# A change to a kernel

A Trainium2 kernel in Tile. Each change is traced through the code before it is run; then its result is given, and at the end why.

## The inputs

From the reference program:

~~~python
D_MODEL = 1024
BATCH = 1
SEQ = 512
DEPTH = 1
MEM_LEN = 256
MIX_WIDTH = D_MODEL
GDN_HEADS = 4
GDN_HEAD_DIM = 128
GDN_WIDTH = GDN_HEADS * GDN_HEAD_DIM
CFM_WIDTH = MIX_WIDTH - GDN_WIDTH
GDN_SHORT_CONV = 4
CHUNK = 64
CFM_KERNEL = 31
XATTN_HEADS = 4
XATTN_HEAD_DIM = D_MODEL // XATTN_HEADS
D_FF = 2816
FFN_CONV = 3
EPS = 1e-6
IN_COLS = 4 * GDN_WIDTH + 2 * GDN_HEADS + 2 * CFM_WIDTH
DEPTH_2 = 2
N_A_LAYERS = DEPTH_2 // 2
N_B_LAYERS = DEPTH_2 - N_A_LAYERS
RET_HEADS = 4
RET_QK_DIM = 256
RET_V_DIM = 512
RET_WIDTH = RET_HEADS * RET_V_DIM
RET_QK_WIDTH = RET_HEADS * RET_QK_DIM
RET_CHUNK = 128
ROPE_BASE = 10000.0
SB_HEADS = 8
SB_QK_DIM = 128
SB_V_DIM = 256
SB_QK_WIDTH = SB_HEADS * SB_QK_DIM
SB_WIDTH = SB_HEADS * SB_V_DIM
SB_BLOCK = 128
_drawn_inputs = setup_inputs
def setup_inputs(seed=0):
    out = dict(first_inputs(seed))
    for name, value in second_inputs(seed + 1).items():
        if name != "x":
            out[name + "_2"] = value
    return out
def setup_inputs(seed=0):
    import zlib
    import numpy as np
    out = dict(_drawn_inputs(seed))
    spreads = {}
    factors = {'cfm_ln_b': 3.114,
     'ffn_conv_b': 2.749,
     'ret_norm_post_2': 5.823,
     'kv_norm_2': 6.609,
     'sb_norm_pre_2': 6.175,
     'sb_norm_post_2': 6.991}
    for name, (base, spread) in spreads.items():
        noise = np.random.default_rng([zlib.crc32(name.encode()), seed]).standard_normal(out[name].shape)
        drawn = base * np.exp(spread * noise) if base else spread * noise
        out[name] = __import__('jax').numpy.asarray(drawn.astype(out[name].dtype))
    for name, factor in factors.items():
        out[name] = (out[name] * factor).astype(out[name].dtype)
    return out
~~~

## The kernel

This version passes the check below. Parts that the changes do not touch are left out, as marked.

~~~python
import math
from collections import deque
from contextlib import ExitStack
import numpy as np
import concourse.bass as bass
import concourse.tile as tile
from concourse import mybir
F32 = mybir.dt.float32
F32R = mybir.dt.float32r
I32 = mybir.dt.int32
AF = mybir.ActivationFunctionType
ALU = mybir.AluOpType
PSUM = bass.MemoryType.PSUM
P = 128
T = 512
NTB = 4
D = 1024
NKB = 8
EPS = 1e-6
MEM = 256
GH = 4
# ... lines 22 to 26 left out
for _n, _c in (("convw", 48), ("gnorm", 1), ("cfmw", 124), ("cfmb", 4), ("lng", 4), ("lnb", 4),
               ("fcw", 132), ("fcb", 44), ("kvn", 8), ("sbn", 8), ("alog", 4), ("dtb", 4),
               ("g0", 8), ("g2", 8), ("g4", 8), ("memg", 8), ("retg", 8)):
# ... lines 30 to 34 left out
for _n, _c in (("ident", 128), ("cum", 128), ("ones", 128), ("neg", 128), ("m1", 128), ("lvl", 6 * 64),
               ("sbn1", 128), ("sbb", 128)):
    _KCOLS[_n] = (_nk, _nk + _c)
    _nk += _c
NKC = _nk
def shape_constants():
    k = np.zeros((P, NKC), np.float32)
    i = np.arange(P)
    def put(n, a):
        k[:, _KCOLS[n][0]:_KCOLS[n][1]] = a
    put("ident", np.eye(P))
# ... lines 46 to 52 stand in the diff
        lv.append(((i[:, None] // s) % 2 == 1) & (i[:, None] // (2 * s) == m[None, :] // s))
    put("lvl", np.concatenate(lv, 1))
    put("sbn1", (i[None, :] >= i[:, None]))
    put("sbb", (i[None, :] < i[:, None]))
    half = 128
    inv = (np.float32(1.0) / (np.float32(10000.0) ** (np.arange(half, dtype=np.float32) / np.float32(half)))).astype(np.float32)
    ang = (np.arange(T, dtype=np.float32)[:, None] * inv[None, :]).astype(np.float32)
    rope = np.concatenate([np.cos(ang).T, np.sin(ang).T], 1).astype(np.float32)
    d = np.zeros((4, P, T), np.float32)
    tt = np.arange(T)
    for h in range(4):
        lg = math.log1p(-2.0 ** (-5 - h))
        diff = tt[None, :] - i[:, None]
        d[h] = np.where(diff >= 0, np.exp(lg * np.maximum(diff, 0)), 0.0) / 16.0
    return k, rope, d
def lay_a(w, starts):
    K = w.shape[0]
    return np.ascontiguousarray(np.stack(
        [w[:, s:s + P].reshape(K // P, P, P).transpose(1, 0, 2).reshape(P, K) for s in starts]))
def lay_b(w, order):
    return np.ascontiguousarray(np.stack(
        [w[kg * 256:kg * 256 + 256, c:c + 512].reshape(2, P, 512).transpose(1, 0, 2).reshape(P, 1024)
         for kg, c in order]))
def lay_all(inp):
    f = {n: np.asarray(a) for n, a in inp.items()}
    col = lambda v: v.reshape(-1, P).T
    w_in = f["w_in"][0]
# ... lines 80 to 85 left out
    cf = 2056
# ... lines 87 to 116 left out
    cols = {
# ... lines 118 to 128 left out
    o["kc"], o["rope"], o["rd"] = shape_constants()
    return {n: np.ascontiguousarray(a) for n, a in o.items()}
class Fill:
    def __init__(self):
        self.q = deque()
    def add(self, g):
        self.q.append(g)
    def take(self, us):
        while us > 0 and self.q:
            try:
                us -= next(self.q[0])
            except StopIteration:
                self.q.popleft()
    def drain(self):
        self.take(1e9)
def run(g):
    for _ in g:
        pass
def block_kernel(ctx, tc, i, out, upto=5):
    nc = tc.nc
    PE, ACT, DVE, GP = nc.tensor, nc.scalar, nc.vector, nc.gpsimd
    ctx.enter_context(tc.manual_schedule(engines={mybir.EngineType.PE}))
    const = ctx.enter_context(tc.tile_pool(name="const", bufs=1))
    wp = ctx.enter_context(tc.tile_pool(name="w", bufs=1))
    xp = ctx.enter_context(tc.tile_pool(name="x", bufs=1))
# ... lines 154 to 160 stand in the diff
        return U((P, n), F32R, name + "h"), U((P, n), F32R, name + "l")
    def H4(name):
        return up.tile([P, D], F32, tag="h", bufs=4, name=name)
    def ACC(name="acc"):
        return pp.tile([P, 512], F32, tag="acc", bufs=5, name=name)
# ... lines 166 to 178 stand in the diff
        return cols[:, a:b] if k is None else cols[:, a + k:a + k + 1]
    def K(n, a0=0, a1=None):
        a, b = _KCOLS[n]
        return kc[:, a + a0:(b if a1 is None else a + a1)]
    ident = K("ident")
    V = {}
    def f32(ap):
        return ap.bitcast(F32) if ap.dtype != F32 else ap
    def weight(src, name, view, scale=None):
        raw = wp.tile([P, 1024], F32, tag="raw", bufs=NRAW, name="raw_" + name)
        nc.sync.dma_start(raw, src)
        hi = wp.tile([P, 1024], F32R, tag="whi", bufs=NW, name="hi_" + name)
        lo = wp.tile([P, 1024], F32R, tag="wlo", bufs=NW, name="lo_" + name)
        if scale is None:
            ACT.copy(hi, raw)
            DVE.tensor_tensor(lo, raw, f32(hi), op=ALU.subtract)
        else:
            w = 1024 // len(scale)
            for k, s in enumerate(scale):
                q = slice(k * w, (k + 1) * w)
                ACT.activation(hi[:, q], raw[:, q], AF.Copy, scale=s)
                DVE.scalar_tensor_tensor(lo[:, q], raw[:, q], s, f32(hi[:, q]), op0=ALU.mult, op1=ALU.subtract)
        c = P if view == "a" else 512
        return (hi.rearrange("p (k c) -> p k c", c=c), lo.rearrange("p (k c) -> p k c", c=c))
    def split(src, hi, lo):
        ACT.copy(hi, src)
        DVE.tensor_tensor(lo, src, f32(hi), op=ALU.subtract)
    def mm3(ps, a, b, start, stop):
        PE.matmul(ps, a[0], b[0], start=start, stop=False)
        PE.matmul(ps, a[0], b[1], start=False, stop=False)
        PE.matmul(ps, a[1], b[0], start=False, stop=stop)
# ... lines 210 to 213 left out
    def dense_a(ps, w, x, cs=slice(None)):
        for k in range(NKB):
            mm3(ps[:, cs], kx(w, k), (x[0][:, k, cs], x[1][:, k, cs]), k == 0, k == NKB - 1)
            if k % 2:
                yield 1.3
    def dense_first(blocks, box, x):
        for hf in range(2):
            box["turn"](hf)
            for w, ps in blocks:
                run(dense_a(ps, w, x, slice(hf * 256, hf * 256 + 256)))
    def tokens_b(ps, wsrc, w0, nk, lhs, name, scale=None, kgs=None):
        for kg in (range(nk // 2) if kgs is None else kgs):
            w = weight(wsrc[w0 + kg], name, "b", None if scale is None else scale[2 * kg:2 * kg + 2])
            for tb in range(len(ps)):
                for k in range(2):
                    kk = 2 * kg + k
                    mm3(ps[tb], lhs(kk, tb), kx(w, k), kk == 0, kk == nk - 1)
                yield 1.3
    def xl(x):
        return lambda k, tb: (x[0][:, k, tb * P:(tb + 1) * P], x[1][:, k, tb * P:(tb + 1) * P])
    def rsqrt(x, n, a, b, name="rs", x1=None):
        v, hx, y, q = (col([P, n], name + "_" + c) for c in "vhyq")
# ... lines 236 to 242 stand in the diff
        for _ in range(3):
            if n == 1:
                DVE.tensor_scalar(q, y, y, hx, op0=ALU.mult, op1=ALU.mult)
            else:
                DVE.tensor_tensor(q, y, y, op=ALU.mult)
# ... lines 248 to 265 stand in the diff
            pt = AUX(name + "_pt").rearrange("p (k t) -> p k t", k=2)
            for q in range(2):
                for t in range(2):
                    PE.transpose(pt[:, q, t * P:(t + 1) * P],
                                 hs2[t][(kb + q) // 4][:, ((kb + q) % 4) * P:((kb + q) % 4 + 1) * P], ident)
            if gcol is None:
                d = (slice(None), slice(kb, kb + 2), slice(c0, c0 + 256))
                split(pt, x[0][d], x[1][d])
            else:
                for q in range(2):
                    d = (slice(None), kb + q, slice(c0, c0 + 256))
                    ACT.activation(x[0][d], pt[:, q, :], AF.Copy, scale=C(gcol, kb + q))
                    DVE.scalar_tensor_tensor(x[1][d], pt[:, q, :], C(gcol, kb + q), f32(x[0][d]),
                                             op0=ALU.mult, op1=ALU.subtract)
    def new_x(name, n=T):
        return (xp.tile([P, NKB, n], F32R, tag="xhi", name=name + "hi"),
                xp.tile([P, NKB, n], F32R, tag="xlo", name=name + "lo"))
    def gload(ap, name):
        g = [U(name=name + "a"), U(name=name + "b")]
        for k in range(2):
# ... lines 286 to 293 stand in the diff
            h = V["h"][tb]
            yg = []
            for k in range(2):
# ... lines 297 to 309 stand in the diff
        def turn(self, hf):
            if self.x is None:
                self.x = new_x(self.name)
            turn_pair([self.hs.pop(2 * hf), self.hs.pop(2 * hf + 1)], self.x, hf * 256, self.gcol, self.name)
    def first_blocks(bd, wsrc, names, scale=None):
        blocks = []
        bd.turn(0)
        for q, n in enumerate(names):
            blocks.append((weight(wsrc[q], n, "a", None if scale is None else scale[q]), ACC(n)))
            run(dense_a(blocks[-1][1], blocks[-1][0], bd.x, slice(0, 256)))
        bd.turn(1)
        for w, ps in blocks:
            run(dense_a(ps, w, bd.x, slice(256, 512)))
            yield ps
    def out_half_then_tok(wsrc, lhs, nk, bd, name, w0=0, ys=None, first=None):
        ps, g = first if first is not None else begin_half(wsrc, lhs, nk, name, w0)
        run(g)
        y0 = []
        for tb in range(NTB):
            if ys is None:
                y0.append(U(name=name + "ys"))
                ACT.copy(y0[tb], ps[tb])
            else:
                y0.append(ys[0][tb])
                DVE.tensor_tensor(y0[tb], y0[tb], ps[tb], op=ALU.add)
        ws = [weight(wsrc[w0 + nk // 2 + q], name + "v%d" % q, "b") for q in range(nk // 2)]
        for tb in range(NTB):
            p1 = ACC(name + "y1")
            for kk in range(nk):
                mm3(p1, lhs(kk, tb), kx(ws[kk // 2], kk % 2), kk == 0, kk == nk - 1)
            if ys is not None:
                DVE.tensor_tensor(ys[1][tb], ys[1][tb], p1, op=ALU.add)
                p1 = ys[1][tb]
            bd.post(tb, [y0[tb], p1])
    def begin_half(wsrc, lhs, nk, name, w0=0):
        ps = [ACC(name + "y0") for _ in range(NTB)]
# ... lines 346 to 374 stand in the diff
        pab = AUX("pab")
        for k in range(NKB):
# ... lines 377 to 384 stand in the diff
            pt = AUX("pabt", (P, 32))
            for c in range(4):
                PE.transpose(pt[:, c * 8:c * 8 + 8], sab[0:8, c * P:(c + 1) * P], ident[0:8, 0:8])
            ptv = pt.rearrange("p (c e) -> p c e", e=8)
            DVE.tensor_tensor(v16(AL), ptv[:, :, 0:4], bc4(C("dtb")), op=ALU.add)
            ACT.activation(v16(BE), ptv[:, :, 4:8], AF.Sigmoid)
            DVE.tensor_scalar(T0, AL, -1.0, None, op0=ALU.mult)
            DVE.tensor_tensor(T0, T0, AL, op=ALU.min)
            ACT.activation(T0, T0, AF.Exp)
            ea = col([P, 4], "ea")
            ACT.activation(ea, C("alog"), AF.Exp)
            DVE.tensor_scalar(T1, T0, 2.0, None, op0=ALU.add)
            DVE.reciprocal(T1, T1)
            DVE.tensor_tensor(T0, T0, T1, op=ALU.mult)
            DVE.tensor_tensor(T1, T0, T0, op=ALU.mult)
            DVE.tensor_scalar(T2, T1, 1.0 / 15, 1.0 / 13, op0=ALU.mult, op1=ALU.add)
            for n in (11, 9, 7, 5, 3, 1):
                DVE.tensor_tensor(T2, T2, T1, op=ALU.mult)
                DVE.tensor_scalar(T2, T2, 1.0 / n, None, op0=ALU.add)
            DVE.scalar_tensor_tensor(T2, T2, 2.0, T0, op0=ALU.mult, op1=ALU.mult)
            DVE.scalar_tensor_tensor(T2, AL, 0.0, T2, op0=ALU.max, op1=ALU.add)
            DVE.scalar_tensor_tensor(v16(G), v16(T2), -1.0, bc4(ea), op0=ALU.mult, op1=ALU.mult)
        def decay2():
            pg = AUX("pgc", (P, 32))
            PE.matmul(pg[:, 0:16], K("cum"), G, start=True, stop=True)
            PE.matmul(pg[:, 16:32], K("ones"), G, start=True, stop=True)
            DVE.tensor_copy(GC, pg[:, 0:16])
            DVE.tensor_tensor(KD, pg[:, 16:32], GC, op=ALU.subtract)
            ACT.activation(EGL, pg[:, 16:32], AF.Exp)
# ... lines 414 to 433 stand in the diff
            for d in range(1, 4):
                DVE.scalar_tensor_tensor(a[:, d:], ps[:, :T - d], C("convw", blk * 4 + 3 - d), a[:, d:],
# ... lines 436 to 466 stand in the diff
            return a[:, c * 4:c * 4 + 4].unsqueeze(2).broadcast_to((P, 4, n))
        def rows(src, c, name):
            pr = AUX(name)
# ... lines 470 to 507 stand in the diff
        half = lambda t, c: t[c // 2][:, (c % 2) * 512:(c % 2) * 512 + 512]
# ... lines 509 to 524 stand in the diff
            at = U(name="AT")
            DVE.tensor_tensor(at, pq, E[c], op=ALU.mult)
            AT[c], Um[c] = at, um
            F.take(2.5)
        for c in range(4):
            pm = AUX("mt")
            for hd in range(4):
                PE.transpose(hv(pm)[:, hd, :], hv(half(M, c))[:, hd, :], ident)
            ACT.copy(half(Ti, c), pm)
        for lv in range(6):
# ... lines 535 to 541 stand in the diff
                for q in range(2):
                    for hd in range(4):
                        PE.matmul(plv[:, q, hd, :], hv(Um[pr * 2 + q])[:, hd, :],
                                  even(hv(half(Ti, pr * 2 + q))[:, hd, :]), start=True, stop=True)
                xx = U(name="X")
# ... lines 547 to 553 stand in the diff
                for q in range(2):
                    for hd in range(4):
# ... lines 556 to 562 stand in the diff
                    PE.transpose(hv(pm)[:, hd, :], hv(half(Ti, c))[:, hd, :], ident)
                ACT.copy(half(M, c), pm)
        pre_ = {}
        def pre(c):
# ... lines 567 to 573 stand in the diff
            if c < 3:
                kd = U(name="kd")
                DVE.tensor_tensor(hv(kd), hv(pk), bch(KD, c), op=ALU.mult)
            pv = AUX("vt")
            for hd in range(4):
                PE.transpose(hv(pv)[:, hd, :], vh[hd][:, cs(c)], ident)
# ... lines 580 to 629 stand in the diff
                if c:
                    PE.matmul(hv(pvn)[:, hd, :], hv(wT)[:, hd, :], hv(S)[:, hd, :], start=False, stop=True)
            vn = U(name="vn")
            ACT.copy(vn, pvn)
            if pend:
                next(pend, None)
            F.take(1.5)
            if c < 3:
                pS = AUX("S")
                for hd in range(4):
                    PE.matmul(hv(pS)[:, hd, :], hv(kd)[:, hd, :], hv(vn)[:, hd, :], start=True, stop=True)
                Sn = U(name="S")
                if c:
                    DVE.tensor_tensor(hv(Sn), hv(S), bch(EGL, c), op=ALU.mult)
                    DVE.tensor_tensor(Sn, Sn, pS, op=ALU.add)
                else:
                    DVE.tensor_copy(Sn, pS)
            po = ACC("o")
            for hd in range(4):
                if c:
# ... lines 650 to 666 stand in the diff
                    PE.matmul(pc[:, c:c + 1], ca[b][:, c * P:(c + 1) * P], K("ones", 0, 1), start=b == 0, stop=b == 3)
            mu = col([P, 4], "lnmu")
            DVE.tensor_scalar(mu, pc, 1.0 / 512, None, op0=ALU.mult)
            yield 1
            pr = AUX("lnmr")
            for c in range(4):
                PE.transpose(pr[:, c * P:(c + 1) * P], mu[:, c:c + 1].broadcast_to((P, P)), ident)
            sqs = []
            for b in range(4):
                DVE.tensor_tensor(ca[b], ca[b], pr, op=ALU.subtract)
                sq = U(name="lnsq")
                ACT.activation(sq, ca[b], AF.Square)
                sqs.append(sq)
            yield 4
            pc = AUX("lnv", (P, 4))
            for c in range(4):
                for b in range(4):
                    PE.matmul(pc[:, c:c + 1], sqs[b][:, c * P:(c + 1) * P], K("ones", 0, 1), start=b == 0, stop=b == 3)
            r = rsqrt(pc, 4, 1.0 / 512, EPS, "ln")
            yield 3
            pr = AUX("lnr")
            for c in range(4):
                PE.transpose(pr[:, c * P:(c + 1) * P], r[:, c:c + 1].broadcast_to((P, P)), ident)
            for b in range(4):
                DVE.tensor_tensor(ca[b], ca[b], pr, op=ALU.mult)
                ACT.activation(ca[b], ca[b], AF.Silu, scale=C("lng", b), bias=C("lnb", b))
                o = UR("c")
# ... lines 694 to 727 stand in the diff
            ps = ACC("mk")
            for q in range(2):
                w = weight(i["xa_k"][b + q], "mk", "a")
                for us in dense_a(ps[:, q * MEM:(q + 1) * MEM], w, x):
                    yield us / 2
            split(ps, kh, kl)
            for q in range(2):
                kT.append((kh[:, q * MEM:(q + 1) * MEM], kl[:, q * MEM:(q + 1) * MEM]))
    def memory_v(x, v):
        for hf in range(2):
            ps = [ACC("mv") for _ in range(2)]
            yield from tokens_b(ps, i["xa_v"], hf * 4, 8, xl(x), "mv")
# ... lines 740 to 742 left out
    def stage2(bd, kT, v):
        q = {}
        oT = {}
# ... lines 746 to 748 left out
        def qblk(b):
            ps = ACC("xq")
            run(dense_a(ps, weight(i["xa_q"][b], "xq", "a"), bd.x))
# ... lines 752 to 783 left out
        def pv(hd):
            for e in range(2):
                po = AUX("xo")
# ... lines 787 to 792 left out
        for b, ps in enumerate(first_blocks(bd, i["xa_q"], ["xq"] * 4)):
# ... lines 794 to 809 left out
        F = Fill()
# ... lines 811 to 818 left out
    def stage3(bx, bd):
# ... lines 820 to 829 left out
        def glu(b, c0, c1):
            ACT.activation(c0, c0, AF.Silu)
            DVE.tensor_tensor(c0, c0, c1, op=ALU.mult)
            m[b] = UR("m")
            split(c0, *m[b])
# ... lines 835 to 842 left out
        for n, ps in enumerate(first_blocks(bx, i["f_up"], ["up"] * 4)):
# ... lines 844 to 862 left out
    def out_add(ys, wsrc, w0, lhs, bd, name, ws=None):
        if ws is None:
            ws = [weight(wsrc[w0 + q], name, "b") for q in range(4)]
        for tb in range(NTB):
# ... lines 867 to 881 left out
    def stage4(bx, bd):
# ... lines 883 to 897 left out
        def av(hd, v, sc, on):
            for tb in range(NTB):
                po = AUX("ro")
# ... lines 901 to 932 left out
        pend = None
        for hd in range(4):
# ... lines 935 to 942 left out
            else:
                o_, oT_ = on, []
                qk_heads(hd, lambda n: [turn(o_[k], oT_) for k in ((0, 1), (2, 3), (), ())[n]])
                pend = out_add(ys, i["r_out"], (hd - 1) * 4, lambda k, tb, oT_=oT_: kx(oT_[tb], k), None, "ro")
# ... lines 947 to 963 left out
            on = []
# ... lines 965 to 973 left out
            else:
# ... lines 975 to 977 left out
                oT = []
# ... lines 979 to 1010 left out
    def stage5(bx, bd):
# ... lines 1012 to 1017 left out
        pend = None
# ... lines 1019 to 1021 left out
        for p in range(4):
# ... lines 1023 to 1031 left out
            W, wts, sgs, oT = {}, {}, {}, []
# ... lines 1033 to 1062 left out
            def pv(hd):
                for e in range(2):
                    po = AUX("so")
# ... lines 1066 to 1084 left out
            for tb in range(NTB):
                v.append(UR("sv"))
# ... lines 1087 to 1096 left out
            pend = out_add(ys, i["s_out"], p * 4, lambda k, tb, oT=oT: cut(oT[k], tb * P, (tb + 1) * P),
                           bd if p == 3 else None, "so")
        run(pend)
    lhs, kT, v = stage1()
    b1 = Boundary(gload(i["norm_g"][1], "gp"), "g2", "x2", upto == 1)
    out_half_then_tok(i["w_out"], lhs, 8, b1, "wo")
    if upto < 2:
        return
    lhs, first = stage2(b1, kT, v)
    b2 = Boundary(gload(i["norm_g"][3], "gp"), "g4", "x3", upto == 2)
    out_half_then_tok(i["xa_o"], lhs, 8, b2, "xo", first=first)
    if upto < 3:
        return
    b3 = Boundary(gload(i["norm_g"][5], "gp"), "retg", "x4", upto == 3)
# ... lines 1111 to 1117 stand in the diff
    b5 = Boundary(gload(i["sb_post"][0], "gp"), None, "x6", True)
    stage5(b4, b5)
def kernel(**inputs):
    import concourse.bacc as _bacc
    from concourse.bass_utils import run_bass_kernel_spmd as _run
    nc = _bacc.Bacc("TRN2", target_bir_lowering=False, num_devices=1)
    arrays, args = {}, {}
    for name, a in lay_all(inputs).items():
        arrays[f"in_{name}_dram"] = a
        args[name] = nc.dram_tensor(f"in_{name}_dram", a.shape, mybir.dt.from_np(a.dtype), kind="ExternalInput").ap()
    out = nc.dram_tensor("out_0_dram", (T, D), F32, kind="ExternalOutput").ap()
# ... lines 1129 to 1131 left out
    return r.results[0]["out_0_dram"].reshape(1, T, D)
~~~

## The check

Each version is built for the chip and then run in the instruction-level simulator with its race detector on. The run must end, and the outputs must be finite and agree with the reference within bounds. A version can fail by a data race, a semaphore race, a deadlock, NaN or inf, wrong values, a read of memory that it has not written, or a refusal by the build. The simulator fills memory that was never written with NaN and refuses most reads of bytes that still belong to an earlier tile. Tile gives a tile its slot at its first write; tiles of one tag take their slots in the order in which the code first writes them, while other ready work may be reordered; a deadlock over slots is found when the kernel is built. The race detector takes semaphore waits and drains, with what follows from them, as order. Queue order serves between TensorE's matmuls and transposes, except in the row-tile case below; on another engine it does not order a compute instruction's write after an earlier compute instruction's read, whatever the distance. It also counts as data races, when nothing orders them, two engines on one PSUM bank and 32-partition quadrant, reads included; two matmuls from different row tiles of one tiling mode into one bank and quadrant; and two Pool instructions in which different Q7 cores both read or both write the same 16 partitions, the cores being counted from each operand's start partition. A wait on an engine's compute instruction covers its earlier compute instructions. Most reads of SBUF or PSUM bytes last written under another tensor's name are refused, padding included.

## Change 1, to the kernel above

~~~diff
--- before.py
+++ after.py
@@ -46,7 +46,7 @@
     put("cum", (i[:, None] <= i[None, :]))
     put("ones", 1.0)
     put("neg", np.where(i[None, :] >= i[:, None], 0.0, -1e30))
-    put("m1", (i[:, None] % 2 == 0) & (i[None, :] == i[:, None] + 1))
+    put("m1", -1.0 * ((i[:, None] % 2 == 0) & (i[None, :] == i[:, None] + 1)))
     m = np.arange(64)
     lv = []
     for s in (2, 4, 8, 16, 32, 64):
@@ -154,7 +154,8 @@
     up = ctx.enter_context(tc.tile_pool(name="u", bufs=1))
     sp = ctx.enter_context(tc.tile_pool(name="s", bufs=1))
     pp = ctx.enter_context(tc.tile_pool(name="ps", bufs=1, space=PSUM))
-    NU, NW, NRAW = 44, 6, 3
+    NU, NW, NRAW, FI = 44, 6, 3, 1
+    NC = {1: 40, 2: 16, 4: 16, 6: 4, 8: 8, 16: 4}
     def U(shape=(P, 512), dt=F32, name="u"):
         return up.tile(list(shape), dt, tag="u", bufs=NU, name=name)
     def UR(name, n=512):
@@ -166,13 +167,15 @@
     def AUX(name="aux", shape=(P, 512)):
         return pp.tile(list(shape), F32, tag="aux", bufs=3, name=name)
     def col(shape, name="c"):
-        return sp.tile(list(shape), F32, tag="c%d" % int(np.prod(shape[1:])), bufs=8, name=name)
+        return sp.tile(list(shape), F32, tag="c%d" % int(np.prod(shape[1:])), bufs=NC[int(np.prod(shape[1:]))], name=name)
     cols = const.tile([P, NCOL], F32, name="cols")
     kc = const.tile([P, NKC], F32, name="kc")
-    def load_h(eng):
+    eps = const.tile([P, 1], F32, name="eps")
+    GP.memset(eps, EPS)
+    def load_h(engs):
         h = [H4("h%d" % tb) for tb in range(NTB)]
         for tb in range(NTB):
-            eng.dma_start(h[tb], i["x"][tb * P:(tb + 1) * P, :])
+            engs[tb].dma_start(h[tb], i["x"][tb * P:(tb + 1) * P, :])
         return h
     def C(n, k=None):
         a, b = _COLS[n]
@@ -236,7 +239,10 @@
         if x1 is not None:
             DVE.tensor_tensor(q, x, x1, op=ALU.add)
             x = q
-        DVE.tensor_scalar(v, x, a, b, op0=ALU.mult, op1=ALU.add)
+        if isinstance(b, float):
+            DVE.tensor_scalar(v, x, a, b, op0=ALU.mult, op1=ALU.add)
+        else:
+            DVE.scalar_tensor_tensor(v, x, a, b, op0=ALU.mult, op1=ALU.add)
         DVE.tensor_scalar(hx, v, 0.5, None, op0=ALU.mult)
         DVE.tensor_scalar(y.bitcast(I32), v.bitcast(I32), 1, None, op0=ALU.logical_shift_right)
         DVE.tensor_scalar(y.bitcast(I32), y.bitcast(I32), -1, RSQRT_MAGIC_NEG, op0=ALU.mult, op1=ALU.add)
@@ -248,18 +254,32 @@
                 DVE.tensor_tensor(q, q, hx, op=ALU.mult)
             DVE.scalar_tensor_tensor(y, q, 1.5, y, op0=ALU.subtract, op1=ALU.mult)
         return y
+    def rsqrt_act(s, a, name):
+        y, m, q, r = (col([P, 1], name + "_" + c) for c in "ymqr")
+        ACT.activation(y, s, AF.Abs_reciprocal_sqrt, scale=a, bias=eps)
+        DVE.tensor_scalar(m, s, -0.5 * a, -0.5 * EPS, op0=ALU.mult, op1=ALU.add)
+        DVE.tensor_scalar(q, y, y, m, op0=ALU.mult, op1=ALU.mult)
+        DVE.scalar_tensor_tensor(r, q, 1.5, y, op0=ALU.add, op1=ALU.mult)
+        return r
     def halves(ap):
         return [ap[:, 0:512], ap[:, 512:1024]]
-    def sumsq_rsqrt(hv, name):
+    def sumsq_rsqrt(hv, name, act):
         s = [col([P, 1], name + "s%d" % k) for k in range(2)]
         for k in range(2):
             ACT.activation(U(name="junk"), hv[k], AF.Square, accum_out=s[k])
-        return rsqrt(s[0], 1, 1.0 / D, EPS, name, x1=s[1])
-    def normed(hv, name):
-        r = sumsq_rsqrt(hv, name)
+        if not act:
+            return rsqrt(s[0], 1, 1.0 / D, EPS, name, x1=s[1])
+        t = col([P, 1], name + "t")
+        DVE.tensor_tensor(t, s[0], s[1], op=ALU.add)
+        return rsqrt_act(t, 1.0 / D, name)
+    def normed(hv, name, act=True, eng=None):
+        r = sumsq_rsqrt(hv, name, act)
         hs = [U(name=name + "_hs") for _ in range(2)]
         for k in range(2):
-            ACT.activation(hs[k], hv[k], AF.Copy, scale=r)
+            if eng is None:
+                ACT.activation(hs[k], hv[k], AF.Copy, scale=r)
+            else:
+                eng.tensor_scalar(hs[k], hv[k], r, None, op0=ALU.mult)
         return hs
     def turn_pair(hs2, x, c0, gcol, name):
         for kb in range(0, NKB, 2):
@@ -286,8 +306,8 @@
             nc.sync.dma_start(g[k], ap[k * 512:(k + 1) * 512].partition_broadcast(P))
         return g
     class Boundary:
-        def __init__(self, g, gcol, name, last):
-            self.g, self.gcol, self.name, self.last = g, gcol, name, last
+        def __init__(self, g, gcol, name, last, act=True):
+            self.g, self.gcol, self.name, self.last, self.act = g, gcol, name, last, act
             self.hs = {}
             self.x = None
         def post(self, tb, y):
@@ -297,13 +317,13 @@
                 t = U(name="yg")
                 DVE.tensor_tensor(t, y[k], self.g[k], op=ALU.mult)
                 yg.append(t)
-            r = sumsq_rsqrt(y, self.name + "y")
+            r = sumsq_rsqrt(y, self.name + "y", self.act)
             for k, hh in enumerate(halves(h)):
                 DVE.scalar_tensor_tensor(hh, yg[k], r, hh, op0=ALU.mult, op1=ALU.add)
                 if self.last:
                     nc.sync.dma_start(out[tb * P:(tb + 1) * P, k * 512:(k + 1) * 512], hh)
             if not self.last:
-                self.hs[tb] = normed(halves(h), self.name)
+                self.hs[tb] = normed(halves(h), self.name, self.act)
         def __getitem__(self, k):
             assert k == "turn"
             return self.turn
@@ -346,29 +366,32 @@
         return ps, tokens_b(ps, wsrc, w0, nk, lhs, name + "w")
     def stage1():
         nc.sync.dma_start(kc[:, 0:P], i["kc"][:, 0:P])
-        V["h"] = load_h(nc.scalar)
-        nc.sync.dma_start(cols, i["cols"])
-        nc.sync.dma_start(kc[:, P:], i["kc"][:, P:])
+        nc.scalar.dma_start(cols, i["cols"])
+        V["h"] = load_h([nc.sync, nc.sync, nc.scalar, nc.scalar])
+        wab = U((P, 64), F32, "wab")
+        nc.scalar.dma_start(wab, i["w_ab"])
+        nc.scalar.dma_start(kc[:, P:], i["kc"][:, P:])
         bd = Boundary(None, "g0", "x1", False)
         for tb in range(NTB):
-            bd.hs[tb] = normed(halves(V["h"][tb]), "x1")
-        cf, ca = [], []
-        def glu(pa, pb):
-            b = len(cf)
+            bd.hs[tb] = normed(halves(V["h"][tb]), "x1", eng=DVE)
+        cf, ca = [None] * 4, [None] * 4
+        def glu(b, pa, pb):
             sg = U(name="cfs")
             ACT.activation(sg, pb, AF.Sigmoid)
             c = U(name="cfc")
             DVE.tensor_tensor(c, pa, sg, op=ALU.mult)
-            cf.append(c)
             a = U(name="cfacc")
             ACT.activation(a, c, AF.Identity, scale=C("cfmw", b * 31 + 30), bias=C("cfmb", b))
-            ca.append(a)
+            cf[b], ca[b] = c, a
         pss = list(first_blocks(bd, i["w_in"], ["cfa", "cfb"] * 2))
         x = bd.x
-        glu(pss[0], pss[1])
-        glu(pss[2], pss[3])
-        wab = U((P, 64), F32, "wab")
-        nc.sync.dma_start(wab, i["w_ab"])
+        glu(0, pss[0], pss[1])
+        glu(1, pss[2], pss[3])
+        def cfm_blk(b):
+            pa, pb = ACC("cfa"), ACC("cfb")
+            yield from dense_a(pa, weight(i["w_in"][2 * b], "cfa", "a"), x)
+            yield from dense_a(pb, weight(i["w_in"][2 * b + 1], "cfb", "a"), x)
+            glu(b, pa, pb)
         wh, wl = UR("wab", 64)
         split(wab, wh, wl)
         wv = [a.rearrange("p (k c) -> p k c", c=8) for a in (wh, wl)]
@@ -377,8 +400,8 @@
             mm3(pab[0:8, :], kx(wv, k), kx(x, k), k == 0, k == NKB - 1)
         sab = U(name="sab")
         ACT.copy(sab[0:8, :], pab[0:8, :])
-        gd = const.tile([P, 10, 16], F32, name="gd")
-        AL, BE, G, GC, BG, KD, EGL, T0, T1, T2 = (gd[:, k, :] for k in range(10))
+        gd = const.tile([P, 16, 16], F32, name="gd")
+        AL, BE, G, GC, BG, KD, EGL, T0, T1, T2, SSQ, QE, RK, LB, BR = (gd[:, k, :] for k in range(15))
         v16 = lambda a: a.rearrange("p (c h) -> p c h", h=4)
         bc4 = lambda a: a.unsqueeze(1).broadcast_to((P, 4, 4))
         def decay1():
@@ -414,20 +437,12 @@
             ACT.activation(KD, KD, AF.Exp)
             ACT.activation(BG, GC, AF.Exp)
             DVE.tensor_tensor(BG, BG, BE, op=ALU.mult)
-        wi = 4
-        for b in range(2):
-            pa, pb = ACC("cfa"), ACC("cfb")
-            run(dense_a(pa, weight(i["w_in"][wi], "cfa", "a"), x))
-            if b == 0:
-                decay1()
-            run(dense_a(pb, weight(i["w_in"][wi + 1], "cfb", "a"), x))
-            wi += 2
-            glu(pa, pb)
-            if b == 1:
-                decay2()
-        def conv4(e, hd, w):
+        wi = 8
+        raws = [[None] * GH for _ in range(3)]
+        qh, kh, vh = raws
+        def conv4(e, hd):
             ps = ACC("qkv")
-            yield from dense_a(ps, weight(i["w_in"][w], "qkv", "a"), x)
+            yield from dense_a(ps, weight(i["w_in"][wi + 3 * hd + e], "qkv", "a"), x)
             blk = e * 4 + hd
             a = U(name="qkva")
             ACT.activation(a, ps, AF.Copy, scale=C("convw", blk * 4 + 3))
@@ -436,31 +451,6 @@
                                          op0=ALU.mult, op1=ALU.add)
             ACT.activation(a, a, AF.Silu)
             raws[e][hd] = a
-        raws = [[None] * GH for _ in range(3)]
-        qh, kh, vh = raws
-        gate = [None] * GH
-        rl2 = {}
-        def l2a(hd):
-            pc = AUX("l2c", (P, 8))
-            for e in range(2):
-                sq = U(name="l2sq")
-                ACT.activation(sq, raws[e][hd], AF.Square)
-                for c in range(4):
-                    PE.matmul(pc[:, e * 4 + c:e * 4 + c + 1], sq[:, c * P:(c + 1) * P], K("ones", 0, 1), start=True, stop=True)
-            rl2[hd] = rsqrt(pc, 8, 1.0, EPS, "l2")
-        def l2b(hd):
-            for e in range(2):
-                pr = AUX("l2r")
-                for c in range(4):
-                    PE.transpose(pr[:, c * P:(c + 1) * P], rl2[hd][:, e * 4 + c:e * 4 + c + 1].broadcast_to((P, P)), ident)
-                DVE.scalar_tensor_tensor(raws[e][hd], raws[e][hd], (P ** -0.5) if e == 0 else 1.0, pr,
-                                         op0=ALU.mult, op1=ALU.mult)
-        def gate_blk(hd, w):
-            ps = ACC("gate")
-            yield from dense_a(ps, weight(i["w_in"][w], "gate", "a"), x)
-            a = U(name="gate")
-            ACT.activation(a, ps, AF.Silu)
-            gate[hd] = a
         def hv(t):
             return t.rearrange("p (h c) -> p h c", h=4)
         def bch(a, c, n=P):
@@ -470,38 +460,62 @@
             for hd in range(4):
                 PE.transpose(pr[:, hd * P:(hd + 1) * P], src[:, c * 4 + hd:c * 4 + hd + 1].broadcast_to((P, P)), ident)
             return pr
+        gate = []
+        def gate_blk(hd):
+            ps = ACC("gate")
+            yield from dense_a(ps, weight(i["w_in"][wi + 12 + hd], "gate", "a"), x)
+            if hd == 0:
+                gate.extend(U(name="gate") for _ in range(4))
+            for c in range(4):
+                ACT.activation(hv(gate[c])[:, hd, :], ps[:, c * P:(c + 1) * P], AF.Silu)
+        pss = ACC("l2c")
+        b4 = lambda a, n=4: a.unsqueeze(1).broadcast_to((P, n, a.shape[1]))
+        def l2a(hd):
+            for e in range(2):
+                sq = U(name="l2sq")
+                ACT.activation(sq, raws[e][hd], AF.Square)
+                for c in range(4):
+                    o = e * 16 + c * 4 + hd
+                    PE.matmul(pss[:, o:o + 1], sq[:, c * P:(c + 1) * P], K("ones", 0, 1), start=True, stop=True)
+        def l2b():
+            DVE.tensor_scalar(QE, pss[:, 0:16], EPS * P, EPS * EPS * P, op0=ALU.mult, op1=ALU.add)
+            DVE.tensor_copy(RK, rsqrt(pss[:, 16:32], 16, 1.0, EPS, "l2"))
+            ACT.activation(LB, RK, AF.Ln)
+            DVE.tensor_tensor(LB, LB, GC, op=ALU.subtract)
+            DVE.tensor_tensor(BR, BE, RK, op=ALU.mult)
+            DVE.tensor_tensor(BG, BG, RK, op=ALU.mult)
+            DVE.tensor_tensor(KD, KD, RK, op=ALU.mult)
         E = [None] * 4
         def decay_rows(c):
             pr = rows(GC, c, "gcr")
             e = U(name="E")
-            for hd in range(4):
-                DVE.scalar_tensor_tensor(hv(e)[:, hd, :], hv(pr)[:, hd, :], GC[:, c * 4 + hd:c * 4 + hd + 1], K("neg"),
-                                         op0=ALU.subtract, op1=ALU.add)
-            ACT.activation(e, e, AF.Exp)
+            DVE.tensor_tensor(hv(e), hv(pr), b4(K("neg")), op=ALU.add)
             E[c] = e
         for hd in range(GH):
             for e in range(2):
-                run(conv4(e, hd, wi + 3 * hd + e))
+                run(conv4(e, hd))
                 if hd and e == 0:
                     l2a(hd - 1)
-                if hd and e == 1:
-                    l2b(hd - 1)
+                if hd == 0 and e == 0:
+                    decay1()
+                if hd == 2 and e == 0:
+                    decay2()
         F = Fill()
         for hd in range(GH):
-            F.add(conv4(2, hd, wi + 3 * hd + 2))
+            F.add(conv4(2, hd))
+        F.add(cfm_blk(2))
         for hd in range(GH):
-            F.add(gate_blk(hd, wi + 12 + hd))
+            F.add(gate_blk(hd))
+        F.add(cfm_blk(3))
+        mem_hs = memory_rows()
+        decay_rows(0)
+        decay_rows(1)
         F.take(5)
         l2a(3)
+        l2b()
         F.take(1)
-        decay_rows(0)
-        decay_rows(1)
-        F.take(1)
-        l2b(3)
         decay_rows(2)
         decay_rows(3)
-        F.take(3)
-        b4 = lambda a, n=4: a.unsqueeze(1).broadcast_to((P, n, a.shape[1]))
         AT, Um = [None] * 4, [None] * 4
         Ti = [H4("Ti%d" % k) for k in range(2)]
         M = [H4("M%d" % k) for k in range(2)]
@@ -509,16 +523,19 @@
         def cs(c):
             return slice(c * P, (c + 1) * P)
         for c in range(4):
+            for hd in range(4):
+                ACT.activation(hv(E[c])[:, hd, :], hv(E[c])[:, hd, :], AF.Exp, bias=LB[:, c * 4 + hd:c * 4 + hd + 1])
             pk = AUX("kk")
             for hd in range(4):
                 PE.matmul(hv(pk)[:, hd, :], kh[hd][:, cs(c)], kh[hd][:, cs(c)], start=True, stop=True)
             um = U(name="U")
             DVE.tensor_tensor(um, pk, E[c], op=ALU.mult)
-            pb = rows(BE, c, "br")
+            F.take(1)
+            pb = rows(BR, c, "br")
             DVE.tensor_tensor(um, um, pb, op=ALU.mult)
             m = half(M, c)
             DVE.tensor_tensor(hv(m), hv(um), b4(K("m1")), op=ALU.mult)
-            DVE.scalar_tensor_tensor(hv(m), hv(m), -1.0, b4(ident), op0=ALU.mult, op1=ALU.add)
+            DVE.tensor_tensor(hv(m), hv(m), b4(ident), op=ALU.add)
             pq = AUX("qk")
             for hd in range(4):
                 PE.matmul(hv(pq)[:, hd, :], kh[hd][:, cs(c)], qh[hd][:, cs(c)], start=True, stop=True)
@@ -535,7 +552,7 @@
             s = 2 << lv
             even = lambda a: a.rearrange("p (b two s) -> p b two s", two=2, s=s)[:, :, 0, :]
             X = []
-            F.take(1)
+            F.take(FI)
             for pr in range(2):
                 pl = AUX("lt")
                 plv = pl.rearrange("p (c h m) -> p c h m", c=2, h=4)
@@ -547,7 +564,7 @@
                 DVE.tensor_tensor(xx.rearrange("p (h m) -> p h m", m=64), pl.rearrange("p (h m) -> p h m", m=64),
                                   b4(K("lvl", lv * 64, lv * 64 + 64), 8), op=ALU.mult)
                 X.append(xx.rearrange("p (c h m) -> p c h m", c=2, h=4))
-            F.take(1)
+            F.take(FI)
             for pr in range(2):
                 px = AUX("tx")
                 pxv = px.rearrange("p (c h m) -> p c h m", c=2, h=4)
@@ -556,7 +573,7 @@
                         PE.matmul(pxv[:, q, hd, :], hv(half(M, pr * 2 + q))[:, hd, :], X[pr][:, q, hd, :], start=True, stop=True)
                 te = Ti[pr].rearrange("p (hb two s) -> p hb two s", two=2, s=s)[:, :, 0, :]
                 DVE.tensor_tensor(te, te, px.rearrange("p (hb s) -> p hb s", s=s), op=ALU.subtract)
-            F.take(1)
+            F.take(FI)
             for c in range(4):
                 pm = AUX("mt")
                 for hd in range(4):
@@ -567,7 +584,7 @@
             pk = AUX("kt")
             for hd in range(4):
                 PE.transpose(hv(pk)[:, hd, :], kh[hd][:, cs(c)], ident)
-            kbg = kd = wT = None
+            kbg = kd = wT = qg = None
             if c:
                 kbg = U(name="kbg")
                 DVE.tensor_tensor(hv(kbg), hv(pk), bch(BG, c), op=ALU.mult)
@@ -580,50 +597,45 @@
             bv = U(name="bv")
             DVE.tensor_tensor(hv(bv), hv(pv), bch(BE, c), op=ALU.mult)
             if c:
+                pr = rows(GC, c, "gcr")
+                qg = U(name="qg")
+                ACT.activation(qg, pr, AF.Exp)
+                for hd in range(4):
+                    DVE.tensor_tensor(hv(qg)[:, hd, :], hv(qg)[:, hd, :], qh[hd][:, cs(c)], op=ALU.mult)
+                F.take(1.2)
                 pw = AUX("w")
-                F.take(1.2)
                 for hd in range(4):
                     PE.matmul(hv(pw)[:, hd, :], hv(kbg)[:, hd, :], hv(half(M, c))[:, hd, :], start=True, stop=True)
                 wT = U(name="wT")
                 ACT.activation(wT, pw, AF.Copy, scale=-1.0)
-            pr = rows(GC, c, "gcr")
-            qg = None
-            if c:
-                qg = U(name="qg")
-                ACT.activation(qg, pr, AF.Exp)
-                for hd in range(4):
-                    DVE.tensor_tensor(hv(qg)[:, hd, :], hv(qg)[:, hd, :], qh[hd][:, cs(c)], op=ALU.mult)
             pre_[c] = (kd, bv, wT, qg)
-        oT = []
+        oT = [None] * 4
         def onorm(c, po):
             osb = U(name="osb")
-            for hd in range(4):
-                DVE.scalar_tensor_tensor(hv(osb)[:, hd, :], hv(po)[:, hd, :], C("gnorm"), gate[hd][:, cs(c)],
-                                         op0=ALU.mult, op1=ALU.mult)
+            ACT.activation(osb, po, AF.Copy, scale=C("gnorm"))
             sq = U(name="osq")
             ACT.activation(sq, po, AF.Square)
             yield
             pc = AUX("oc", (P, 4))
             for hd in range(4):
                 PE.matmul(pc[:, hd:hd + 1], hv(sq)[:, hd, :], K("ones", 0, 1), start=True, stop=True)
-            r = rsqrt(pc, 4, 1.0 / P, EPS, "on")
+            r = rsqrt(pc, 4, 1.0 / P, QE[:, c * 4:c * 4 + 4], "on")
             yield
             pr = AUX("or")
             for hd in range(4):
                 PE.transpose(hv(pr)[:, hd, :], r[:, hd:hd + 1].broadcast_to((P, P)), ident)
             DVE.tensor_tensor(osb, osb, pr, op=ALU.mult)
+            DVE.tensor_tensor(osb, osb, gate[c], op=ALU.mult)
             oh, ol = UR("o")
             split(osb, oh, ol)
-            oT.append((hv(oh), hv(ol)))
-        S = None
+            oT[c] = (hv(oh), hv(ol))
+        S = Sn = None
         pend = None
-        for hd in range(0):
-            pass
+        late = []
         pre(0)
         pre(1)
         for c in range(4):
             kd, bv, wT, qg = pre_.pop(c)
-            F.take(1)
             pvn = AUX("vn")
             for hd in range(4):
                 PE.matmul(hv(pvn)[:, hd, :], hv(half(M, c))[:, hd, :], hv(bv)[:, hd, :], start=True, stop=(c == 0))
@@ -650,17 +662,27 @@
                     PE.matmul(hv(po)[:, hd, :], hv(S)[:, hd, :], hv(qg)[:, hd, :], start=True, stop=False)
                 PE.matmul(hv(po)[:, hd, :], hv(vn)[:, hd, :], hv(AT[c])[:, hd, :], start=(c == 0), stop=True)
             S = Sn
-            if pend:
+            F.take(1.2)
+            if pend and c < 2:
+                late.append(pend)
+            elif pend:
                 next(pend, None)
+            if c == 1:
+                F.take(4)
+            if c == 2:
+                F.drain()
+                for g in late:
+                    next(g, None)
             pend = onorm(c, po)
             next(pend)
             if c < 2:
                 pre(c + 2)
-        def cfm_finish():
+        def taps(bs):
             for d in range(1, 31):
-                for b in range(4):
+                for b in bs:
                     DVE.scalar_tensor_tensor(ca[b][:, d:], cf[b][:, :T - d], C("cfmw", b * 31 + 30 - d), ca[b][:, d:],
                                              op0=ALU.mult, op1=ALU.add)
+        def cfm_finish():
             pc = AUX("lnm", (P, 4))
             for c in range(4):
                 for b in range(4):
@@ -694,34 +716,34 @@
                 split(ca[b], *o)
                 cT.append(o)
         cT = []
-        F.drain()
-        xm, kT, v = memory_x(), [], {}
+        xm, kT, v = new_x("xm", MEM), [], {}
+        turn_pair(mem_hs, xm, 0, "memg", "xm")
         F.add(memory_k(xm, kT))
         F.add(memory_v(xm, v))
         F.take(2.5)
         next(pend, None)
         F.take(3)
         next(pend, None)
-        F.take(20)
+        taps([0, 1])
+        taps([2, 3])
+        F.take(15)
         for us in cfm_finish():
             F.take(us)
         F.drain()
-        V["h"] = load_h(nc.sync)
+        V["h"] = load_h([nc.sync] * 4)
         def lhs(k, tb):
             if k < 4:
                 return kx(oT[tb], k)
             return cut(cT[k - 4], tb * P, (tb + 1) * P)
         return lhs, kT, v
-    def memory_x():
-        x = new_x("xm", MEM)
+    def memory_rows():
         hs = []
         for mb in range(2):
             m = [U(name="mema"), U(name="memb")]
             for k in range(2):
                 nc.sync.dma_start(m[k], i["mem"][mb * P:(mb + 1) * P, k * 512:(k + 1) * 512])
-            hs.append(normed(m, "xm"))
-        turn_pair(hs, x, 0, "memg", "xm")
-        return x
+            hs.append(normed(m, "xm", act=False))
+        return hs
     def memory_k(x, kT):
         for b in range(0, 8, 2):
             kh, kl = UR("mk")
@@ -1111,7 +1133,7 @@
     stage3(b2, b3)
     if upto < 4:
         return
-    b4 = Boundary(gload(i["ret_post"][0], "gp"), None, "x5", upto == 4)
+    b4 = Boundary(gload(i["ret_post"][0], "gp"), None, "x5", upto == 4, act=False)
     stage4(b3, b4)
     if upto < 5:
         return
~~~

### Trace

1. Hunks in order.
- `m1` constant gets a factor -1.
- `FI`, and `NC` as `bufs` per `col` tag (c1 40, c2 16, c4 16, c6 4, c8 8, c16 4).
- `eps` tile [128,1], `GP.memset`; `load_h` takes one engine per block.
- `rsqrt` accepts a tensor `b`; new `rsqrt_act` with `Abs_reciprocal_sqrt`; `act` and `eng` flags.
- Stage 1 loads move between the SP and ACT queues; `wab` is loaded early; `cfm_blk` becomes a generator.
- `gd` grows to [128,16,16]: SSQ, QE, RK, LB, BR.
- `wi = 8`; old `l2a`, `l2b`, `gate_blk` removed.
- `gate` per chunk; `pss = ACC("l2c")` (tag acc, 5 slots); new `l2a`, `l2b`; Exp leaves `decay_rows`; the Fill gains `cfm_blk(2)`, `cfm_blk(3)`; `memory_rows` is called early.
- Chunk loop: Exp with bias LB, `rows(BR)`, `m + ident`.
- `pre` reordered; `onorm` uses QE and `gate[c]`; `oT` indexed; `late` list.
- `taps` split out; `new_x("xm")` after the loop; `act=False` on `b4`.

2. Norm algebra. `rsqrt_act`: v = a·s+EPS, m = -v/2, q = y²m, r = (q+1.5)·y, one Newton step. The Trainium skill, ScalarE: Activation LUTs, warns of accuracy for `Rsqrt` and `Reciprocal`; about `Abs_reciprocal_sqrt` the Trainium skill does not say. A Newton step squares a small relative error. `eps` is written by the memset before any use as bias. Both `eng.tensor_scalar` operands are SBUF. Weight indices: `cfm_blk(2)` uses 4, 5, `cfm_blk(3)` 6, 7, `wi + 3*hd + e` runs 8 to 19, gates 20 to 23, as before.

3. Folded l2 norm. Let rk = RK and k raw. With j on partitions and i on columns, E = exp(GC_i + neg + ln rk_j - GC_j) = decay·rk_j. `um = pk·E·BR_i` = k_j·k_i·rk_j·rk_i·beta_i·decay, equal to the old value. `at` = k_j·q_i·rk_j·decay, with q raw. BG and KD multiply transposed k rows per token, so the factor RK fits. `po` is the true o times s = sqrt(128(ssq+EPS)). Then o·rsqrt(mean o² + EPS) = po·rsqrt(mean po² + EPS·s²), and EPS·s² = EPS·128·ssq + EPS²·128 = QE. Column `o = e*16 + c*4 + hd` matches the (c h) layout. -m1·um + ident matches the old line. `decay2()` at hd 2 writes GC, BG, KD before `l2b`. The arithmetic agrees.

4. `pss` columns: each matmul has `start=True, stop=True` on one column, so cleared bits lose no data. All 32 columns are written by `l2a(0..3)` before `l2b`. The slot is held from `l2a(0)` to `l2b`, beside one or two `qkv` tiles, out of 5. `rsqrt(..., 16)` takes 4 tiles v, hx, y, q of tag c16, exactly 4 slots.

5. Does each `pend` generator run to its end? `onorm` needs three `next` calls: first osb and sq, second pc and rsqrt, third the transposes, `gate[c]` and `oT[c] =`.
- c=0: `pend` is None; `onorm(0)` created, call 1.
- c=1: call 2 of `onorm(0)` after `ACT.copy(vn, pvn)`; then `late.append`; `onorm(1)` call 1.
- c=2: call 2 of `onorm(1)`; `pend and c < 2` is false, so `elif pend: next(pend, None)` is call 3 of `onorm(1)`. Then `F.drain()`, then call 3 of `onorm(0)`. `onorm(2)` call 1.
- c=3: calls 2 and 3 of `onorm(2)`; the last two of `onorm(3)` follow the loop.
All four `oT` get set. But call 3 of `onorm(1)` precedes `F.drain()`, and it runs `DVE.tensor_tensor(osb, osb, gate[c], ...)` on all of `gate[1]`. Are all four `gate_blk` traced by then?

6. Cost of the queue. `dense_a` yields 1.3 four times: 5.2 a block. Items: four `conv4` 20.8, `cfm_blk(2)` 10.4 (31.2), four gates 20.8 (52.0), that is 40 yields. The gate activations of hd 3 are traced only by the 41st `next`, the one raising StopIteration. `take(us)` consumes ceil(us/1.3) yields, and a StopIteration costs nothing.

7. Yields consumed before call 3 of `onorm(1)`.
- `F.take(5)`: 4. `F.take(1)`: 1. Total 5.
- Chunk loop, each c: `take(1)` 1, `take(2.5)` 2; 12. Total 17.
- Six levels, three `take(FI)` each: 18. Total 35.
- `pre(0)`: none. `pre(1)`: `take(1.2)` 1. Total 36.
- c=0: `take(1.5)` 2, `take(1.2)` 1, `pre(2)` 1. Total 40.
- c=1: `take(1.5)` needs a further `next`: `gate_blk(3)` finishes and writes hd 3 of all four gates; then 2 yields of `cfm_blk(3)`, total 42. `take(1.2)` 43, `take(4)` 4 more, 47, `pre(3)` 48.
- c=2: `take(1.5)` finishes `cfm_blk(3)` with `glu(3, ...)`.
So `gate[0..3]` are complete in c=1, before the first read in c=2. The suspicion closes on that `take(1.5)`.

8. `vh[hd]` for `pre(0)`: `conv4(2,3)` ends at the 17th `next`, inside the chunk loop. `cf[2]` ends at yield 25, `cf[3]` in c=2; `taps` reads them after the loop.

9. `new_x("xm", MEM)` shares tags xhi, xlo of a `bufs=1` pool with `x`. The last reader of `x` is `cfm_blk(3)`, traced by c=2; `turn_pair` comes after the loop. No cycle there.

10. Tag acc under the late norms. `po` is read only in call 1 (`osb`, `sq`), so it is released at once. Fill items hold at most pa and pb. Peak 3 of 5. Tag aux: `pc` is consumed inside call 2; `r` of `onorm(0)` lives in c4 from c=1 to c=2, across 4 more allocations of 16 slots. In `pre`, pk, pv, pr, pw each have their readers traced before the next needs the slot.

11. Tag u, 44 slots, live count at the peaks.
- Level loop late: cf, ca of 3 blocks 6; q, k, v 12; `mem_hs` 4; AT 4; Um 4; gate 4; X 2. Total 36. E is dead after `at`.
- `memory_rows`: cf, ca 4; q, k 8; 4 m, 4 hs, junk; about 22.
- Scan, c=0 after `pre(2)`: cf, ca 6, qkv 12, mem 4, AT1-3 3, gate 4 = 29; `pre(1)` kd, bv, wT, qg 4; `pre(2)` those and kbg 5; S 1; osb, sq 2. Total 41.
- c=1: 29, pre1 4, pre2 4, S, Sn, vn 3, osb0, sq0 2 = 42; sq0 and bv1 go after use. osb1, sq1 come after `po` frees AT1, vn, S, qg; kd, wT go before it. Then 28 + pre2 4 + S 1 + osb0, osb1, sq1 3 = 36; `pre(3)` adds kbg, bv, qg, wT = 40 and frees q, k, v progressively.
- c=2: qkv gone, so `glu(3)` and the `oT` pairs fit.
The peak is about 42 of 44, if slots come from a free pool.

12. Queues. The ACT queue issues DMAs for `cols`, h2, h3, `wab`, `kc[:, P:]`; Tile orders their readers. `wab` holds a u slot until `split`. The `load_h` reload still follows the last use of Ti and M on tag h. Extra SBUF is under 2 KiB per partition; the total cannot be formed.

13. Engine legality. `scalar_tensor_tensor(v, pc, a, QE)` has one PSUM tensor input; so has the `decay_rows` add with a broadcast SBUF input. ACT reads `pss` nowhere; DVE reads it after the last PE write. `gate_blk` reads `ps` on ACT only. Ln of RK: `rsqrt` carries a negated magic constant, y ← (q-1.5)·y flips sign each step, so a negative start and 3 steps give a positive y; the old code used it as positive. exp(-1e30) gives 0, finite.

14. No fault is certain. The riskiest new access is the read of `gate[1]` before `F.drain()`, closed by `F.take(1.5)` at c=1. Residual risks, in order: refusal of `Abs_reciprocal_sqrt` or of SBUF space, a slot deadlock on tag u at 42 of 44, precision of Ln. The forecast is a pass.

Verdict before the run: it passes the check (chance of passing: 66 in 100).

### Result

The version passed the check.

## Why change 1 passed

A near version read memory that it had not written, or went out of bounds:

~~~text
RuntimeError: Attempt to read data for sbuf tensor gate_1904 (id: 224) accessed memory that's potentially conflicting with
  - X_1598 (line 160, 
~~~

From that version to this one:

~~~diff
--- before.py
+++ after.py
@@ -504,8 +504,8 @@
         for hd in range(GH):
             F.add(conv4(2, hd))
-        for b in (2, 3):
-            F.add(cfm_blk(b))
+        F.add(cfm_blk(2))
         for hd in range(GH):
             F.add(gate_blk(hd))
+        F.add(cfm_blk(3))
         mem_hs = memory_rows()
         decay_rows(0)
@@ -610,5 +610,5 @@
                 ACT.activation(wT, pw, AF.Copy, scale=-1.0)
             pre_[c] = (kd, bv, wT, qg)
-        oT = []
+        oT = [None] * 4
         def onorm(c, po):
             osb = U(name="osb")
@@ -629,7 +629,8 @@
             oh, ol = UR("o")
             split(osb, oh, ol)
-            oT.append((hv(oh), hv(ol)))
+            oT[c] = (hv(oh), hv(ol))
         S = Sn = None
         pend = None
+        late = []
         pre(0)
         pre(1)
@@ -663,8 +664,14 @@
             S = Sn
             F.take(1.2)
+            if pend and c < 2:
+                late.append(pend)
+            elif pend:
+                next(pend, None)
+            if c == 1:
+                F.take(4)
             if c == 2:
                 F.drain()
-            if pend:
-                next(pend, None)
+                for g in late:
+                    next(g, None)
             pend = onorm(c, po)
             next(pend)
~~~

The weak place is `DVE.tensor_tensor(osb, osb, gate[c], op=ALU.mult)`. It reads all four head columns of `gate[c]`, and each `gate_blk(hd)` writes its columns only after its 4 yields. The rule comes from the code and the message: a read traced before the write can meet the bytes of the slot's earlier tile, and most such reads are refused.

The near version queued both `cfm_blk` ahead of the gates, so head 3 is written after 16 + 16 + 16 = 48 yields. It ran the third `next` of `onorm(0)` at c=1, after 5 + 12 + 18 + 1 + 4 + 3 = 43 yields. Heads 2 and 3 were unwritten. The message names `gate_1904` against `X_1598`, both made by `U` on tag u; likely this is `gate[0]`, as neither the index nor the instruction is named.

Here `F.add(cfm_blk(3))` stands behind the gates, so they finish after 40 yields, in `F.take(1.5)` at c=1. `late.append(pend)` also holds `onorm(0)` until after `F.drain()`, and the first gate read is `gate[1]` at c=2. By count, the reorder alone (43 past 40) would close it, and so would the deferral with `F.take(4)` (48 yields by `pre(3)`); not run.

The trace in hindsight. The forecast was right. Steps 5 to 7 decided it; the yield totals 5, 17, 35, 36, 40, 42, 43, 47, 48 recount correctly.

Step 6, "41st `next`": it is the 49th call, 40 yields plus 9 StopIteration calls. Step 8, "17th `next`": the 20th, 16 plus 4. Neither moves the place where the blocks finish.

Step 13 guessed the sign of `RSQRT_MAGIC_NEG`, whose value is not printed. Step 11 assumed a free pool of slots. Step 12 could not form the SBUF total.

The pass settles that the build accepts `Abs_reciprocal_sqrt` and the space, finds no deadlock on tag u, and that values stay within bounds in the simulator. Accuracy on the chip is not run.

To carry over. When writers of a tile sit in generators drained by a cost budget, count the yields taken up to the first read and compare with the point where the last writer's final lines are traced. Recount after any reorder of the queue or move of the reader.
